# A change to a kernel

A Trainium2 kernel in raw Bass. Each change is traced through the code before it is run; then its result is given, and at the end why.

## The inputs

From the reference program:

~~~python
D_MODEL = 1024
BATCH = 1
SEQ = 256
DEPTH = 1
HEAD_DIM = 64
N_HEADS = 4
BRANCH_W = N_HEADS * HEAD_DIM
N_BRANCH = 4
Q_BLOCK = 128
CMP_BLOCK = 32
SEL_BLOCK = 64
SEL_TOPK = 16
NSA_WINDOW = 512
SWA_WINDOW = 128
SWA_KV_HEADS = 2
RET_CHUNK = 128
RMS_EPS = 1e-6
LN_EPS = 1e-5
NEG_INF = -1e30
TINY = 1e-30
FORCED_SCORE = 1e4
IN_WIDTHS = (
    BRANCH_W, 6 * HEAD_DIM, 3 * N_HEADS, BRANCH_W,
    BRANCH_W, SWA_KV_HEADS * HEAD_DIM, SWA_KV_HEADS * HEAD_DIM, BRANCH_W,
    BRANCH_W, BRANCH_W, BRANCH_W, BRANCH_W,
    BRANCH_W, BRANCH_W, BRANCH_W, BRANCH_W,
)
IN_W = sum(IN_WIDTHS)
IN_OFFSETS = tuple(int(v) for v in np.cumsum(IN_WIDTHS)[:-1])
DEPTH_2 = 2
N_A_LAYERS = DEPTH_2 // 2
N_B_LAYERS = DEPTH_2 - N_A_LAYERS
CONV_WIDTH = 31
DIFF_HEADS = 8
DIFF_HEAD_DIM = 64
DIFF_V_DIM = 2 * DIFF_HEAD_DIM
ROT_DIM = DIFF_HEAD_DIM // 4
ROPE_THETA = 500000.0
MEM_TOKENS = 256
MEM_HEADS = 4
MEM_HEAD_DIM = D_MODEL // MEM_HEADS
SUBLN_EPS = 1e-5
def setup_inputs(seed=0):
    out = dict(first_inputs(seed))
    for name, value in second_inputs(seed + 1).items():
        if name != "x":
            out[name + "_2"] = value
    return out
def setup_inputs(seed=0):
    import zlib
    import numpy as np
    out = dict(_drawn_inputs(seed))
    spreads = {}
    factors = {'b_ada': 3.063,
     'norm_g': 3.098,
     'cmp_pos': 8.0,
     'sink': 8.0,
     'norm_mix_2': 3.468,
     'norm_mem_2': 8.0,
     'norm_ffn_2': 3.117,
     'norm_final_2': 2.963,
     'conv_b_pw1_2': 5.93,
     'conv_ln_g_2': 2.907,
     'conv_ln_b_2': 5.5,
     'conv_b_pw2_2': 3.209,
     'kv_norm_2': 4.857,
     'diff_lambda_k1_2': 4.685,
     'diff_lambda_k2_2': 5.248,
     'diff_subln_g_2': 6.195}
    for name, (base, spread) in spreads.items():
        noise = np.random.default_rng([zlib.crc32(name.encode()), seed]).standard_normal(out[name].shape)
        drawn = base * np.exp(spread * noise) if base else spread * noise
        out[name] = jnp.asarray(drawn.astype(out[name].dtype))
    for name, factor in factors.items():
        out[name] = (out[name] * factor).astype(out[name].dtype)
    return out
~~~

## The kernel

This version passes the check below. Parts that the changes do not touch are left out, as marked.

~~~python
from contextlib import ExitStack
import numpy as np
import concourse.bass as bass
from concourse import mybir
F32 = mybir.dt.float32
F32R = mybir.dt.float32r
I32 = mybir.dt.int32
ALU = mybir.AluOpType
ACT = mybir.ActivationFunctionType
AX = mybir.AxisListType
P = 128
D = 1024
S = 256
NT = S // P
KT = D // P
# ... lines 16 to 27 left out
CK, CN = 4, 512
LINE = 256
# ... lines 30 to 62 left out
    first = np.zeros((P, FIRST_W), np.float32)
# ... lines 64 to 77 left out
    rows = np.arange(NH * NC)[:, None] // NC
# ... lines 79 to 82 left out
def chunks(w, tiles, cols, kind="turned"):
# ... lines 84 to 86 left out
    at = [(ada.shape[1] // 3 * i + q * S, S) for i in (1, 0)]
# ... lines 88 to 94 left out
def weight_plan(w):
    plan = []
    def add(m, *blocks, tiles=KT, kind="turned"):
        for cols in blocks:
            plan.extend(chunks(m, tiles, cols, kind))
    def square(m):
        for f in range(0, KT, CK):
            for c in range(0, D, CN):
                plan.append(chunks(m, KT, [(c, CN)])[f // CK])
    def even(m, tiles=KT, kind="turned"):
        add(m, *[[(c, CN)] for c in range(0, D, CN)], tiles=tiles, kind=kind)
# ... lines 106 to 108 left out
    add(w_in, [(W_C_Q, 512)], kind="still")
    add(w_in, [(W_C_V, 512)])
    gate = [chunk for n in range(2) for chunk in gate_modulation(ada, n)]
    add(w_in, [(W_B_Q, 384)], kind="still")
# ... lines 113 to 125 left out
    values = [chunk for c in range(0, D, CN) for chunk in chunks(w["mem_w_v_2"][0], KT, [(c, CN)])]
# ... lines 127 to 132 left out
    def memory_use(layer):
        even(w["mem_w_q_2"][layer], kind="still")
        square(w["mem_w_o_2"][layer])
    def feed(layer):
# ... lines 137 to 146 left out
        even(d, tiles=FT)
    plan.extend(values[2:])
    square(w["conv_w_pw2_2"][0])
# ... lines 150 to 157 stand in the diff
    feed(1)
    return plan
class At:
# ... lines 161 to 169 left out
        self.k, self.name, self.eng = k, name, eng
        self.n, self.met, self.last, self.chunk, self.logs, self.between, self.round = 0, {}, None, 0, False, None, 0
    def tells(self, sem, *events):
        self.n += 1
        self.last = At(self.name, self.n, sem, self.k.counted(sem, 1))
        self.mark(*events)
        return self.k.sem(sem), 1
# ... lines 177 to 181 left out
    def wait_ge(self, *events):
        if self.k.dry:
            return
        for e in events:
            at = self.k.told[e] if isinstance(e, (str, tuple)) else e
            if at is not None and self.met.get(at.line, 0) < at.n:
                self.eng.wait_ge(self.k.sem(at.sem), at.value)
                self.met[at.line] = at.n
class Ring:
    def __init__(self, name, tensors):
        self.name, self.tensors, self.at, self.keys = name, tensors, {}, []
    def take(self, key):
        if key not in self.at:
# ... lines 195 to 197 left out
    def of(self, key):
        return self.tensors[self.at.get(key, 0) % len(self.tensors)]
    def free(self, key):
        return ("free", self.name, key)
    def before(self, key):
        i = self.at.get(key, 0) - len(self.tensors)
        return self.free(self.keys[i]) if i >= 0 else None
class Operand:
    def __init__(self, name, parts, before=None):
        self.name, (self.high, self.low, *parts), self.before = name, parts, before
        self.parts = parts[0] if parts else None
    def ready(self, chunk):
        return ("ready", self.name, chunk)
    def taken(self, chunk):
        return ("taken", self.name, chunk)
    def free(self, chunk):
        return ("taken", self.before, chunk) if self.before else None
class Kernel:
    N_RAW, N_SPLIT = 4, 3
# ... lines 217 to 225 left out
        self.at = self.base
# ... lines 227 to 232 left out
    def sb(self, name, shape, dt=F32, at=None):
        n = -(-4 * int(np.prod(shape[1:])) // 32) * 32
        if at is None:
            at, self.at = self.at, self.at + n
            assert self.at <= self.limit, (name, self.at)
        return self.nc.alloc_sbuf_tensor_at(name, list(shape), dt, offset=at)
    def to_line(self):
        self.at += -self.at % LINE
    def pair(self, name, tiles, n=S, at=None):
        step = 4 * tiles * n
        return tuple(self.sb(f"{name}_{part}", [P, tiles, n], F32R, None if at is None else at + i * step)[:, :, :]
                     for i, part in enumerate(("high", "low")))
# ... lines 245 to 278 left out
        self.pe, self.vec, self.act, self.pool, self.sp = (
            Lane(self, name, eng) for name, eng in zip(("pe", "vec", "act", "pool", "sp"), engines))
    def layout(self):
        w = self.w
        self.limit = self.top - 4 * FIRST_W
        self.vector_cols = self.sb("vector_cols", [P, N_VECTOR_ROWS])
        self.to_line()
# ... lines 286 to 295 stand in the diff
        for slots, name, more in ((self.w_high, "w_high", HIGH_ROOM), (self.w_low, "w_low", LOW_ROOM)):
            for i in range(self.N_SPLIT):
                self.room(LINE // 4 - more)
# ... lines 299 to 307 stand in the diff
        self.room(432)
        self.vector_rows = self.sb("vector_rows", [N_VECTOR_ROWS, P])
        at, self.vcol = 0, {}
        for name, (*_, n) in VECTORS.items():
            self.vcol[name] = self.vector_cols[:, at:at + n]
# ... lines 313 to 318 left out
        self.product = Ring("product", [bank(f"product{i}") for i in range(4)])
        self.small = Ring("small", [bank(f"small{i}") for i in range(4)])
        common_end = self.at
        self.layout_condition()
        self.at = self.after_gate
        self.layout_branches()
        self.limit = (self.top - 8 * KT * S) // LINE * LINE
        self.mem_op = Operand("mem", self.pair("mem", KT, at=self.limit))
        self.at = common_end
# ... lines 328 to 334 stand in the diff
        self.gate = self.sb("gate", [P, D])
        self.after_gate = self.at
        self.c_row, self.cond_rows, self.cond_cols = self.sb("c_row", [KT, P]), self.sb("cond_rows", [3 * KT, P]), self.sb("cond_cols", [P, 3 * KT])
        self.scaled_x, self.first_diagonal = self.sb("scaled_x", [P, NT, D]), self.sb("first_diagonal", [P, NT, P])
        self.zeros = self.HN[:, 1, 0:P + S]
        self.whole = self.HN[:, 0, :].rearrange("p (k n) -> p k n", n=S)
# ... lines 341 to 357 left out
        self.merged = self.sb("merged", [P, NT, D])
# ... lines 359 to 380 left out
        self.at = after_kv
        self.vals, self.attended = self.sb("vals", [P, NT, D]), self.sb("attended", [P, NT, D])
        self.q_t, self.k_t = self.sb("q_t", [P, DH, S]), self.sb("k_t", [P, DH, S])
        self.diff_rings = self.ring("drows", 4, [P, 512]), self.ring("dturned", 2, [P, 512])
        self.at = after_kv
# ... lines 386 to 390 left out
        self.at = after_junk
# ... lines 392 to 432 left out
    while more or any(tasks or active for tasks, _, active in queues):
# ... lines 434 to 445 left out
def drain(gen):
    for _ in gen:
        pass
# ... lines 449 to 456 left out
def chunk_view(k, t, i):
    pieces, nk, _ = k.plan[i]
# ... lines 459 to 469 left out
        raw, (high, low) = raw_of(k, i), parts_of(k, i, j)
# ... lines 471 to 475 left out
    V, i = k.vec, k.whole_weights[name, n, first]
# ... lines 477 to 489 left out
    rows = k.gate if name == "gate" else k.gains[n // 2]
    return rows[:, n % 2 * CN:(n % 2 + 1) * CN]
def act_chunk(k):
    i = k.act.chunk
    k.act.chunk += 1
    act_split(k, i + k.N_SPLIT - 1)
def vec_chunk(k):
    i = k.vec.chunk
    k.vec.chunk += 1
    vec_split(k, i + k.N_SPLIT - 1)
def pe_block(k, key, x, tiles, items, order=None, inside={}, early={}):
# ... lines 501 to 508 left out
    for step, (first, part) in enumerate(order):
        i = pe.chunk
        high, low = parts_of(k, k.split[i], i % k.N_SPLIT)
# ... lines 512 to 538 left out
def pe_apart(k, key, ring, x):
# ... lines 540 to 542 left out
    for step, first in enumerate(range(0, KT, CK)):
        i = pe.chunk
        pe.chunk += 1
        high, low = parts_of(k, k.split[i], i % k.N_SPLIT)
# ... lines 547 to 560 left out
def pe_columns(k, key, x, tiles, inside={}, early={}):
    return pe_block(k, key, x, tiles, tokens(), None, inside, early)
def pe_square(k, key, x, inside={}):
    return pe_block(k, key, x, KT, [(2 * n + t, 0, t, 0, CN) for n in range(2) for t in range(NT)],
                    [(first, (2 * n, 2 * n + 1)) for first in range(0, KT, CK) for n in range(2)], inside)
def pe_turn(k, key, src, cols, *ready):
    bank = k.small.take(key)
# ... lines 568 to 571 left out
def turned_views(k, key, x, tile0, t, n=CK):
    at = slice(tile0, tile0 + n)
    hi, lo = (v[:, at, t * P:(t + 1) * P] for v in (x.high, x.low))
    return hi, lo, k.small.of(key)[:, 0:P * n].rearrange("p (k n) -> p k n", n=P)
def act_turn(k, key, x, tile0, t, n=CK, scale=1.0):
    hi, _, ps = turned_views(k, key, x, tile0, t, n)
    k.act.wait_ge(x.free(tile0 // CK), ("turned", key))
    k.act.eng.activation(hi, ps, ACT.Copy, scale=scale).then_inc(*k.act.tells("operand_high", ("operand high", key)))
def vec_turn(k, key, x, tile0, t, n=CK, scale=None):
    hi, lo, ps = turned_views(k, key, x, tile0, t, n)
    k.vec.wait_ge(x.free(tile0 // CK), ("turned", key), ("operand high", key))
    if scale is None:
        low = k.vec.eng.tensor_tensor(lo, ps, hi.bitcast(F32), ALU.subtract)
    else:
        low = k.vec.eng.scalar_tensor_tensor(lo, ps, scale, hi.bitcast(F32), ALU.mult, ALU.subtract)
    low.then_inc(*k.vec.tells("operand_low", x.ready(tile0 // CK), k.small.free(key)))
def pool_row(k, sem, dst, vector, *events):
    k.pool.eng.dma_start(dst, vector.rearrange("(a n) -> a n", a=1).broadcast_to((P, vector.shape[0]))).then_inc(*k.landed(sem, *events))
def pool_inverse_root(k, key, sums, width, eps, ready, scale=1.0):
    g, n = k.pool, sums.shape[1]
    mean, root = k.stat(("mean", key), n), k.stat(("root", key), n)
# ... lines 593 to 596 left out
    if scale != 1.0:
        g.wait_ge(g.last)
        g.eng.tensor_scalar(root, root, scale, None, ALU.mult).then_inc(*g.tells("roots", ("root", key)))
class Norm:
    def __init__(self, k, name, x=None, of=None):
        self.k, self.name, self.x, self.of = k, name, x, of or name
    def views(self, n, t):
        at = slice(n * CN, (n + 1) * CN)
        return self.k.X[:, t, at], self.k.HN[:, t, at], self.k.gains[0][:, at]
    def act(self, n, t):
        x, A, k = self.views(n, t)[0], self.k.act, self.k
# ... lines 608 to 611 left out
    def pool_finish(self):
# ... lines 613 to 619 left out
        g.eng.tensor_tensor(self.roots(), mean, k.half[:, 0:NT], ALU.pow).then_inc(*g.tells("roots", ("root", self.name)))
    def roots(self):
        return self.k.stat(("roots", self.name), NT)
    def root(self, t):
        return self.roots()[:, t:t + 1]
    def pe_turn(self, n, b):
        k, key = self.k, (self.name, n, b)
        bank = k.small.take(key)
# ... lines 628 to 633 left out
    def pe_behind(self, step, n, places):
        return {(step, at): lambda b=b: self.pe_turn(n, b) for b, at in enumerate(places)}
# ... lines 636 to 639 left out
    def act_turn(self, n):
        A = self.k.act
        for b in range(2):
            key = (self.name, n, b)
            A.wait_ge(self.x.free(n), ("turned", key))
            for hi, _, ps, gain in self.turned(n, b):
                A.eng.activation(hi, ps, ACT.Copy, scale=gain).then_inc(*A.tells("operand_high", ("operand high", key)))
# ... lines 647 to 649 left out
    def vec_turn(self, n):
        V = self.k.vec
        for b in range(2):
            key = (self.name, n, b)
            V.wait_ge(self.x.free(n), ("turned", key), ("operand high", key))
# ... lines 655 to 660 stand in the diff
        yield
def act_add_to_x(k, norm):
    for step in range(4):
        act_chunk(k)
        if step == 3:
            norm.act_turn(0)
            norm.act_squares(0)
        yield
def vec_add_to_x(k, key, norm):
    for step in range(4):
        if step == 3:
            for t in range(NT):
                vec_add(k, (key, t), ("products", key, 2), norm, 0, t)
        vec_chunk(k)
# ... lines 675 to 679 left out
def vec_add(k, bank, done, norm, n, t, scale=None, *ready):
    V, x, ps = k.vec, k.X[:, t, n * CN:(n + 1) * CN], k.product.of(bank)[:, :]
    V.wait_ge(done, *ready)
    if scale is None:
        add = V.eng.tensor_tensor(x, x, ps, ALU.add)
    else:
        add = V.eng.scalar_tensor_tensor(x, ps, scale, x, ALU.mult, ALU.add)
    add.then_inc(*V.tells("x_sums", ("x", norm.name, n, t), k.product.free(bank)))
ROWS = {"norm_g": 0, "shift": KT, "scale": 2 * KT}
# ... lines 689 to 696 left out
    at = 0
# ... lines 698 to 704 left out
    key, sums = ("columns", q), modulation_sums(k, "first", q)
    bank = k.small.take(key)
# ... lines 707 to 711 left out
    bank = k.small.take(("x", 0))
# ... lines 713 to 719 left out
    bank = k.small.take(("x", q))
# ... lines 721 to 728 left out
    for _ in range(n):
# ... lines 730 to 778 left out
    A, columns, key = k.act, k.stat(("columns", q), 4), ("x", q)
    at, of = slice(q % 2 * 2, q % 2 * 2 + 2), slice(2 * q, 2 * q + 2)
# ... lines 781 to 787 left out
    A = k.act
# ... lines 789 to 808 left out
def vec_first_columns(k, q):
    V, columns, ps = k.vec, k.stat(("columns", q), 4), k.small.of(("columns", q))
    gain, bias, scale = (k.cond_cols[:, ROWS[name] + 2 * q:ROWS[name] + 2 * q + 2] for name in ("norm_g", "shift", "scale"))
# ... lines 812 to 817 left out
    V, at, of = k.vec, slice(q % 2 * 2, q % 2 * 2 + 2), slice(2 * q, 2 * q + 2)
# ... lines 819 to 822 left out
    V = k.vec
# ... lines 824 to 839 left out
    at, n = FIRST[name]
# ... lines 841 to 843 left out
    at, end = FIRST[names[0]][0], sum(FIRST[names[-1]])
    k.pool.eng.dma_start(k.tables[:, at:end], k.w["first_constants"][:, at:end]).then_inc(*k.landed("load_" + names[0], *names))
def act_heads(k, key, b, dst, event, *ready):
    A, bank = k.act, k.product.of((key, b))[:, :].rearrange("p (j n) -> p j n", n=S)
    A.wait_ge(("products", key, 1), *ready)
    heads = dst[0:HD].rearrange("p (j i) n -> p i j n", i=2)
# ... lines 850 to 853 left out
    for step in range(2):
# ... lines 855 to 860 left out
def act_values(k, key, vt, zt, *ready):
    A, w_v, w_z, branch = k.act, vt.shape[-1], zt.shape[-1], key[0]
    for t in range(NT):
        bank = k.product.of((key, t))
# ... lines 865 to 867 left out
    A.logs = False
# ... lines 869 to 878 left out
    for step in range(2):
# ... lines 880 to 885 left out
    V, w_z, branch = k.vec, zt.shape[-1], key[0]
    for t in range(NT):
        bank, z = k.product.of((key, t)), zt[:, t, :]
# ... lines 889 to 898 left out
    for step in range(2):
# ... lines 900 to 903 left out
def vec_chunks(k, n):
    for _ in range(n):
        vec_chunk(k)
        yield
def pe_score_keys(k, key, q, kk, h, *ready):
    bank = k.small.take(key)
# ... lines 910 to 914 left out
    bank, vh, mm = k.small.take(key), slice(h * HD, (h + 1) * HD), k.pe.eng.matmul
# ... lines 916 to 921 left out
    A = k.act
# ... lines 923 to 926 left out
    V = k.vec
# ... lines 928 to 930 left out
    key, y = ("y", branch), k.y_ring.of(branch)
    bank = k.small.take(key)
# ... lines 933 to 936 left out
def turned_y_views(k, branch):
    x = k.y_op[branch]
    hi, lo = (v.rearrange("p k (t n) -> p t k n", t=NT) for v in (x.high, x.low))
    return x, hi, lo, k.small.of(("y", branch))[:, :].rearrange("p (t k n) -> p t k n", t=NT, n=P)
def act_turn_y(k, branch):
    x, hi, _, ps = turned_y_views(k, branch)
    k.act.wait_ge(x.free(0), ("turned", ("y", branch)))
    k.act.eng.activation(hi, ps, ACT.Copy).then_inc(*k.act.tells("operand_high", ("operand high", ("y", branch))))
def vec_turn_y(k, branch):
    x, hi, lo, ps = turned_y_views(k, branch)
# ... lines 947 to 952 left out
    A, key = k.act, ("gate", i, n)
    slot = k.sig.take(key)
    for step in range(2):
# ... lines 956 to 971 left out
    V, key, gate = k.vec, ("branch", i, n), ("gate", i, n)
# ... lines 973 to 975 left out
        at, g, bank = k.merged[:, t, n * CN:(n + 1) * CN], slot[:, t, :], k.product.of((key, t))[:, :]
        V.wait_ge(("products", key), gate)
        if i == ORDER[0]:
            V.eng.scalar_tensor_tensor(at, g, 1.0, bank, ALU.add, ALU.mult).then_inc(*V.tells("merged", k.product.free((key, t)), k.sig.free(gate)))
# ... lines 980 to 982 left out
            V.eng.tensor_tensor(at, at, g, ALU.add).then_inc(*V.tells("merged", ("merged", n, t), k.sig.free(gate)))
# ... lines 984 to 992 left out
    at, n = FIRST[name]
# ... lines 994 to 996 left out
    at, end = FIRST[names[0]][0], sum(FIRST[names[-1]])
# ... lines 998 to 1031 left out
    V, key, decay = k.vec, ("d", h), table(k, "decay", NH)
    bank, slot = k.small.of(key), k.rows.of(key)
# ... lines 1034 to 1039 left out
    V, y, g = k.vec, k.y_ring.of("d"), NT * NH
    o = y[:, :, :].rearrange("p t (h d) -> p (t h) d", d=HD)
    sums, mean, squares, root = (k.stat((s, "d"), g) for s in ("sums", "means", "squares", "root"))
# ... lines 1043 to 1059 left out
    pe, key, n, (rows, turned) = k.pe, ("c", h), S + P, k.stick_rings
# ... lines 1061 to 1063 left out
    sp, sums, after = turned.of(key), k.small.take(("c sums", h)), table(k, "after")
# ... lines 1065 to 1073 left out
    A, key, n, (rows, turned) = k.act, ("c", h), S + P, k.stick_rings
    bank, zt, sp = k.small.of(key)[:, 0:n], rows.of(key)[:, 0:n], turned.of(key)[:, 0:n]
    A.wait_ge(A.last, ("scores", key), rows.before(key))
    A.eng.activation(zt, bank, ACT.Copy, scale=HD ** -0.5).then_inc(*A.tells("sticks_act"))
    A.wait_ge(turned.before(key))
    A.eng.activation(sp, bank, ACT.Abs, scale=HD ** -0.5).then_inc(*A.tells("sticks_act", k.small.free(key)))
# ... lines 1080 to 1082 left out
        A.logs = True
    A.eng.activation(sp, sp, ACT.Exp, scale=-1.0).then_inc(*A.tells("sticks_act"))
    A.wait_ge(A.last)
    A.eng.activation(sp, sp, ACT.Ln, bias=1.0).then_inc(*A.tells("sticks_act", ("softplus", h)))
# ... lines 1087 to 1094 left out
    V, strict, key, n, (rows, turned) = k.vec, table(k, "strict"), ("c", h), S + P, k.stick_rings
# ... lines 1096 to 1104 left out
    bank = k.small.of(("c sums", h))
# ... lines 1106 to 1114 left out
    key, nk, pe = (name, heads[0], t), P * (t + 1), k.pe
# ... lines 1116 to 1519 left out
def pe_first_output(k):
    for n in range(D // CN):
        drain(pe_merge_branch(k, ORDER[-1], n))
    merged = {(n, at): lambda n=n, t=t: pe_turn_merged(k, n, t) for n, t, at in ((0, 0, 12), (0, 1, 20), (1, 0, 8), (1, 1, 16))}
    conv = {(1, 36 + 3 * (NT * h + t)): lambda h=h, t=t: pe_turn_conv(k, h, t) for h in range(2) for t in range(NT)}
# ... lines 1525 to 1597 left out
def pe_memory_keys(k, layer, inside=({}, {}), in_values=({}, {})):
    for n in range(D // CN):
        yield from pe_block(k, ("keys", layer, n), k.mem_op, KT, FEATURES, inside=inside[n])
    for n in range(D // CN):
        yield from pe_columns(k, ("values", layer, n), k.mem_op, KT, in_values[n])
def act_keys_out(k, layer, n):
    A, key = k.act, ("keys", layer, n)
    for b in range(2):
        A.wait_ge(A.last, ("products", key, 1))
        A.eng.activation(k.mem_keys[:, 4 * n + 2 * b:4 * n + 2 * b + 2, :], k.product.of((key, b))[:, :].rearrange("p (k n) -> p k n", n=S),
                         ACT.Copy).then_inc(*A.tells("memory_kv", ("mem keys", layer), k.product.free((key, b))))
def act_values_out(k, layer, n):
# ... lines 1610 to 1674 left out
def act_memory_exp(k, layer, h):
    A, key, scales = k.act, ("mem", layer, h), k.stat(("scales", layer), NT)
    s = k.rows.of(key)[:, :].rearrange("p (t n) -> p t n", t=NT)
    ps = k.small.of((key, "scores"))[:, :].rearrange("p (t n) -> p t n", t=NT)
# ... lines 1679 to 1718 left out
def act_attended(k, layer, h):
    hi, _, ps = attended_views(k, layer, h)
    k.act.wait_ge(("mixed", ("mem", layer, h)))
    k.act.eng.activation(hi, ps, ACT.Copy).then_inc(*k.act.tells("operand_high", ("attended high", layer, h)))
def vec_attended(k, layer, h):
    hi, lo, ps = attended_views(k, layer, h)
# ... lines 1725 to 1727 left out
def vec_memory_tops(k, layer, h):
    V, key = k.vec, ("mem", layer, h)
    k.rows.take(key)
    ps = k.small.of((key, "scores"))[:, :].rearrange("p (t n) -> p t n", t=NT)
# ... lines 1732 to 1779 left out
def pe_feed(k, layer):
# ... lines 1781 to 1790 left out
    for n in range(1, FULL):
        drain(pe_apart(k, ("ffn gate", layer, n), k.product, H))
        drain(pe_apart(k, ("ffn up", layer, n), k.small, H))
    drain(pe_block(k, ("ffn last", layer), H, KT, FEATURES))
# ... lines 1795 to 1806 left out
def act_feed(k, layer, beside=None):
# ... lines 1808 to 1814 left out
    def ups(n, nb):
        slot = k.mids.of((layer, n))
        for b in range(nb):
            f = CK * n + 2 * b
            A.wait_ge(("hidden", layer, f))
            A.eng.activation(k.hidden[layer].high[:, f:f + 2, :], mid_view(slot, b), ACT.Copy).then_inc(
# ... lines 1821 to 1831 left out
    for n in range(1, FULL):
# ... lines 1833 to 1835 left out
        act_chunk(k)
        act_chunk(k)
        gates(n, (0, 1))
        act_chunk(k)
        next(beside, None)
    act_chunk(k)
    ups(FULL - 1, 2)
    act_chunk(k)
    gates(FULL, (0,))
    ups(FULL, 1)
    after = k.norms["after", layer]
    for n in range(D // CN):
        for step in range(-(-FT // CK)):
# ... lines 1849 to 1854 stand in the diff
            for t in range(NT):
                act_last_squares(k, after, n, t)
        if n == 0:
            A.ended(("down", layer))
    A.wait_ge(*k.all_ended(("down", layer)), ("ffn end", layer))
def vec_feed(k, layer, beside=None):
    V, norm, beside = k.vec, k.norms["ffn", layer], iter(beside or ())
    two_roots = k.ffn_roots[:, :].unsqueeze(1).broadcast_to((P, 2, S))
    def gates(n, done, banks):
        slot = k.mids.take((layer, n))
        for b, bank in enumerate(banks):
            at, ps = mid_view(slot, b), k.product.of(bank)[:, :].rearrange("p (k n) -> p k n", n=S)
            V.wait_ge(V.last, done, k.mids.before((layer, n)))
            V.eng.tensor_tensor(at, ps, two_roots, ALU.mult).then_inc(*V.tells("scaled", ("scaled", layer, n, b), k.product.free(bank)))
    def ups(n, done, banks):
        slot = k.mids.of((layer, n))
        for b, bank in enumerate(banks):
            f, hidden = CK * n + 2 * b, k.hidden[layer]
            at, ps = mid_view(slot, b), k.product.of(bank)[:, :].rearrange("p (k n) -> p k n", n=S)
            hi, lo = hidden.high[:, f:f + 2, :], hidden.low[:, f:f + 2, :]
            V.wait_ge(done, ("gated", layer, n, b))
            V.eng.tensor_tensor(at, at, ps, ALU.mult).then_inc(*V.tells("hidden", ("hidden", layer, f), k.product.free(bank)))
            V.wait_ge(("hidden", layer, f), ("hidden high", layer, f))
            V.eng.tensor_tensor(lo, at, hi.bitcast(F32), ALU.subtract).then_inc(*V.tells("operand_low", hidden.ready(f // CK), k.mids.free((layer, n))))
    def add_parts(ring, key, f, dst, *ready):
        bank = ring.of((key, f))
        V.wait_ge(("products", key, f), *ready)
        V.eng.tensor_reduce(dst, bank[:, :].rearrange("p (i n) -> p n i", n=S), AX.X, ALU.add).then_inc(*V.tells("parts_added", ring.free((key, f))))
# ... lines 1883 to 1894 left out
    def ups_of_last(n):
# ... lines 1896 to 1905 left out
        for b in range(2):
            f, at = CK * n + 2 * b, mid_view(slot, b)
            V.wait_ge(("hidden", layer, f), ("hidden high", layer, f))
            V.eng.tensor_tensor(hidden.low[:, f:f + 2, :], at, hidden.high[:, f:f + 2, :].bitcast(F32), ALU.subtract).then_inc(
                *V.tells("operand_low", hidden.ready(f // CK), k.mids.free((layer, n))))
    for step in range(4):
# ... lines 1912 to 1915 left out
        if step == 1:
            for t in range(NT):
                V.wait_ge(("root", norm.name))
                V.eng.tensor_scalar(k.ffn_diagonal[:, t, :], k.ident, norm.root(t), None, ALU.mult).then_inc(
                    *V.tells("ffn_diagonal", ("ffn diagonal", layer)))
            V.wait_ge(("ffn roots", layer))
            V.eng.tensor_copy(k.ffn_roots[:, :], k.small.of(("ffn roots", layer))[:, 0:S]).then_inc(*V.tells("ffn_roots", k.small.free(("ffn roots", layer))))
# ... lines 1923 to 1927 left out
    for n in range(1, FULL):
# ... lines 1929 to 1932 left out
        vec_chunk(k)
        gates_scaled(n)
        vec_chunk(k)
# ... lines 1936 to 1938 left out
    vec_chunk(k)
    key = ("ffn last", layer)
    gates(FULL, ("products", key), [(key, 0)])
    ups(FULL, ("products", key), [(key, 1)])
    after = k.norms["after", layer]
    for n in range(D // CN):
        for step in range(-(-FT // CK)):
# ... lines 1946 to 1951 stand in the diff
            else:
                vec_last_add(k, (("down", layer, n), t), ("first tokens", layer) if n == 1 and t == 0 else ("products", ("down", layer, n)), after, n, t, norm)
        if n == 0:
            V.ended(("down", layer))
    V.wait_ge(*k.all_ended(("down", layer)), ("ffn end", layer))
def pool_feed(k, layer):
    k.norms["ffn", layer].pool_finish()
    if layer == 0:
        pool_lambda_and_rope(k)
    after = k.norms["after", layer]
    if not after.x:
        pool_row(k, "gain0", k.gains[0][:, :], k.w["norm_final_2"], "last gain")
    k.pool.ended(("down", layer))
    if not after.x:
        for t in range(NT):
# ... lines 1967 to 1970 left out
            k.pool.eng.tensor_tensor(after.root(t), mean, k.half[:, 0:1], ALU.pow).then_inc(*k.pool.tells("roots", ("last root", t)))
    k.pool.wait_ge(*k.all_ended(("down", layer)), ("ffn end", layer))
# ... lines 1973 to 1981 left out
def pool_conv(k):
    g = k.pool
    g.eng.dma_start(k.tap_rows[:, :], k.w["conv_w_dw_2"][0]).then_inc(*k.landed("load_taps", "tap rows"))
    g.wait_ge("conv gains free")
    pool_row(k, "gain1", k.gains[1][:, :], k.w["conv_b_pw2_2"][0], "conv b2")
    root = k.stat("ln root", NT)
    g.wait_ge(g.last, "ln variances")
    g.eng.tensor_tensor(root, root, k.half[:, 0:NT], ALU.pow).then_inc(*g.tells("roots", "ln root"))
    g.ended("conv")
    g.wait_ge(*k.all_ended("conv"))
# ... lines 1992 to 1995 left out
def pe_turn_variance(k):
    pe, bank = k.pe, k.small.take("ln variances")
    pe.wait_ge("ln variance", k.small.before("ln variances"))
    for t in range(NT):
        mm = pe.eng.matmul(bank[:, t:t + 1], k.variance[:, t * P:(t + 1) * P], k.ident[:, 0:1], start=t == 0, stop=True, skip_group_check=True)
    mm.then_inc(*pe.tells("ln_sums", "ln variances turned"))
def pe_spread_roots(k):
    pe, bank = k.pe, k.small.take("ln roots")
    pe.wait_ge("ln diagonal", k.small.before("ln roots"))
    pe.eng.matmul(bank[:, 0:S], k.ones, k.diag_root[:, :, :].rearrange("p t n -> p (t n)"), start=True, stop=True).then_inc(*pe.tells("spread", "ln roots"))
# ... lines 2006 to 2064 left out
def act_turn_conv(k):
    for t in range(NT):
        key = ("conv", 0, t)
        ps, whole = turned_conv(k, 0, t)
# ... lines 2069 to 2157 left out
def vec_conv(k):
# ... lines 2159 to 2166 left out
    for t in range(NT):
        key = ("conv", 1, t)
        ps, whole = turned_conv(k, 1, t)
# ... lines 2170 to 2233 left out
    root = k.stat("ln root", NT)
# ... lines 2235 to 2273 left out
def vec_lambda_and_rope(k):
# ... lines 2275 to 2309 left out
    V.eng.tensor_reduce(e, lrow[:, 0:2, :], AX.X, ALU.add).then_inc(*V.tells("lambda_sums", "lambda sums"))
    yield
    V.wait_ge("lambda exps")
    V.eng.tensor_tensor(k.neg_lam, e[:, 1:2], e[:, 0:1], ALU.subtract).then_inc(*V.tells("vec_steps"))
    V.wait_ge(V.last, "rope")
    V.eng.tensor_scalar(k.neg_lam, k.neg_lam, LAMBDA_INIT, None, ALU.subtract).then_inc(*V.tells("vec_steps"))
HALF_GROUPS = [([0, 1], 1), ([2, 3], 1), ([0, 1, 2, 3], 0)]
DIFF_GROUPS = [([h0 + h for h in heads], t) for h0 in (0, 4) for heads, t in HALF_GROUPS]
def pe_turn_heads(k, name, n, t):
    pe_turn(k, (name, n, t), k.attended[:, t, :], [n * CN + P * i for i in range(CK)], ("rotated", name, n, t))
    k.pe.mark((name, "turned"))
def act_turn_heads(k, name, dst, n, t):
    A, key = k.act, (name, n, t)
    A.wait_ge(("turned", key))
    A.eng.activation(dst[:, n * CK:n * CK + 4, t * P:(t + 1) * P], k.small.of(key)[:, :].rearrange("p (k n) -> p k n", n=P), ACT.Copy).then_inc(
        *A.tells("heads", (name, n), k.small.free(key)))
def act_to_heads(k, name, n, t, bank, done, *ready):
    A, dst = k.act, k.attended[:, t, n * CN:(n + 1) * CN]
    A.wait_ge(("root", "kv"), done, *ready)
    A.eng.activation(dst, k.product.of(bank)[:, 0:CN], ACT.Copy, scale=k.norms["after", 0].root(t)).then_inc(
        *A.tells("head_rows", ("rows", name, n, t), k.product.free(bank)))
def vec_rotate(k, name, n, t):
# ... lines 2332 to 2343 left out
    V.eng.tensor_tensor(r1, q4[:, 0], q4[:, 1], ALU.subtract).then_inc(*V.tells("vec_steps"))
    V.eng.tensor_tensor(r2, q4[:, 2], q4[:, 3], ALU.add).then_inc(*V.tells("rotated", ("rotated", name, n, t), k.rotated.free(key)))
def pool_differential(k):
    k.norms["after", 0].pool_finish()
# ... lines 2348 to 2353 left out
def pe_differential(k):
    pe = k.pe
    for step in pe_square(k, "w_k", k.H_kv, k.norms["after", 0].pe_behind(0, 1, WIDE_PLACES)):
# ... lines 2357 to 2375 stand in the diff
                yield
            next(project)
            yield
            next(project)
# ... lines 2380 to 2388 stand in the diff
            r = slice(c * HD, (c + 1) * HD)
            bank = k.small.take((key, c))
            pe.wait_ge(("q heads", heads[0] // 4), k.small.before((key, c)))
            for i, h in enumerate(heads):
                mm = pe.eng.matmul(bank[:, i * nk:(i + 1) * nk], k.q_t[r, h, t * P:(t + 1) * P], k.k_t[r, h, 0:nk],
# ... lines 2394 to 2398 left out
        pe.wait_ge(("differences", key), k.small.before((key, "turned")))
        for c in range(0, nh * nk, P):
            tr = pe.eng.transpose(bank[:, c:c + P], rows[:, c:c + P], k.ident)
# ... lines 2402 to 2408 stand in the diff
                mm = pe.eng.matmul(bank[:, i * P:(i + 1) * P], p[:, b * P:(b + 1) * P], k.vals[:, j, h * P:(h + 1) * P],
                                   start=b == 0, stop=True, skip_group_check=True)
        mm.then_inc(*pe.tells("mixed", ("mixed", key), k.turned.free(key)))
# ... lines 2412 to 2421 left out
    weave([group(*g) for g in DIFF_GROUPS] + [finish_half(0), finish_half(1)], filling, 4)
    pe.mark("differential end")
def act_differential(k):
    A = k.act
    for step in range(4):
        act_chunk(k)
# ... lines 2428 to 2463 stand in the diff
        rows_out(1)
        act_chunk(k)
        turn_queries(1)
# ... lines 2467 to 2474 stand in the diff
            yield
            out(k, 1, n)
        project = act_add_to_x(k, k.norms["mem", 1])
        for half in range(2):
# ... lines 2479 to 2481 left out
            yield
            next(project)
# ... lines 2484 to 2494 stand in the diff
        for c in range(2):
            s = k.rows.of((key, c))[:, :].rearrange("p (h n) -> p h n", n=nk)
# ... lines 2497 to 2506 left out
        A.wait_ge(("mixed", key))
        for i, h in enumerate(heads):
            A.eng.activation(k.attended[:, t, h * P:(h + 1) * P], k.small.of((key, "mixed"))[:, i * P:(i + 1) * P], ACT.Copy, scale=sum0[:, i:i + 1]).then_inc(
                *A.tells("attended", ("attended", heads[0] // 4), k.small.free((key, "mixed"))))
        told["groups"] += 1
    def finish_half(half):
# ... lines 2513 to 2516 left out
        for t in range(NT):
            act_turn(k, ("sub", half, t), k.H_att, half * CK, t, scale=k.vcol["subln_g"])
        told["halves"] += 1
        A.ended("subnorm")
    weave([group(*g) for g in DIFF_GROUPS] + [finish_half(0), finish_half(1)], filling, 4, True)
    A.wait_ge(*k.all_ended("subnorm"), "differential end")
def vec_differential(k):
    V = k.vec
    for step in range(4):
# ... lines 2526 to 2539 stand in the diff
                vec_chunk(k)
            if step:
                for t in range(NT):
                    vec_rotate(k, "q heads", n, t)
            if n:
                vec_chunk(k)
            yield
# ... lines 2547 to 2553 stand in the diff
                yield
            next(project)
            yield
            next(project)
            yield
# ... lines 2559 to 2565 stand in the diff
        rows = []
        for c in range(2):
            bank, s = k.small.of((key, c)), k.rows.take((key, c))[:, :].rearrange("p (h n) -> p h n", n=nk)
# ... lines 2569 to 2573 left out
            V.eng.tensor_reduce(top, s, AX.X, ALU.max).then_inc(*V.tells("vec_steps"))
# ... lines 2575 to 2591 left out
    def finish_half(half):
# ... lines 2593 to 2595 left out
        for t in range(NT):
# ... lines 2597 to 2601 left out
            V.eng.tensor_reduce(sums, sq.rearrange("p (h d) -> p h d", d=P), AX.X, ALU.add).then_inc(
                *V.tells("sub_sums", ("sub sums", half, t), k.rows.free(key)))
        yield
        for t in range(NT):
            o, root = k.attended[:, t, at].rearrange("p (h d) -> p h d", d=P), k.stat(("root", ("sub", half, t)), hs)
            V.wait_ge(("root", ("sub", half, t)))
            V.eng.tensor_tensor(o, o, root.unsqueeze(2).broadcast_to((P, hs, P)), ALU.mult).then_inc(*V.tells("sub_scaled", ("sub scaled", half, t)))
# ... lines 2609 to 2630 left out
def vec_last_add(k, bank, done, last, n, t, norm):
    V, x, ps = k.vec, last.views(n, t)[0], k.product.of(bank)[:, :]
# ... lines 2633 to 2650 left out
def sp_program(k):
# ... lines 2652 to 2656 left out
    values = None
    for i, (pieces, _, into) in enumerate(k.plan):
        if into == ("whole", 0):
            sp.eng.dma_start(k.common[:, rest], w["common_constants"][:, rest]).then_inc(*k.landed("load_common_rest", "common rest"))
        if into[0] == "whole":
# ... lines 2662 to 2665 left out
            values = i, n, slot[:, :, CN:2 * CN], pieces[1][0]
        else:
# ... lines 2668 to 2683 left out
            if values:
                of, n, dst, src = values
                sp.eng.dma_start(dst, src).then_inc(*k.landed(f"load_values{n}", ("weights", of, "values")))
                values = None
# ... lines 2688 to 2735 left out
~~~

## The check

Each version is built for the chip and then run in the instruction-level simulator with its race detector on. The run must end, and the outputs must be finite and agree with the reference within bounds. A version can fail by a data race, a semaphore race, a deadlock, NaN or inf, wrong values, a read of memory that it has not written, or a refusal by the build. The simulator fills memory that was never written with NaN and refuses most reads of bytes that still belong to an earlier tile. The race detector takes semaphore waits and drains, with what follows from them, as order. Queue order serves between TensorE's matmuls and transposes, except in the row-tile case below; on another engine it does not order a compute instruction's write after an earlier compute instruction's read, whatever the distance. It also counts as data races, when nothing orders them, two engines on one PSUM bank and 32-partition quadrant, reads included; two matmuls from different row tiles of one tiling mode into one bank and quadrant; and two Pool instructions in which different Q7 cores both read or both write the same 16 partitions, the cores being counted from each operand's start partition. A wait on an engine's compute instruction covers its earlier compute instructions. Most reads of SBUF or PSUM bytes last written under another tensor's name are refused, padding included.

## Change 1, to the kernel above

~~~diff
--- before.py
+++ after.py
@@ -150,8 +150,9 @@
     memory_use(0)
     feed(0)
     square(w["w_k_shared_2"])
-    square(w["w_v_shared_2"])
-    even(w["diff_w_q_2"][0])
+    for c in range(0, D, CN):
+        add(w["diff_w_q_2"][0], [(c, CN)])
+        add(w["w_v_shared_2"], [(c, CN)])
     memory(1)
     square(w["diff_w_o_2"][0])
     memory_use(1)
@@ -286,10 +287,10 @@
         self.whole_conv = self.sb("whole_conv", [P, KT, S], at=self.at + 4 * KT * S)
         parts = self.sb("H", [P, 2, KT, S], F32R)
         h = parts[:, 0, :, :], parts[:, 1, :, :], parts[:, :, :, :]
-        names = ["first", "merged", "conv", "ln", "mem0", "ffn0", "kv", "q", "att", "mem1", "ffn1"]
+        names = ["first", "merged", "conv", "ln", "mem0", "ffn0", "kv", "att", "mem1", "ffn1"]
         ops = {name: Operand(name, h, before) for before, name in zip([None, *names], names)}
-        self.H_first, self.H_merged, self.H_conv, self.H_ln, self.H_kv, self.H_q, self.H_att = (
-            ops[name] for name in ("first", "merged", "conv", "ln", "kv", "q", "att"))
+        self.H_first, self.H_merged, self.H_conv, self.H_ln, self.H_kv, self.H_att = (
+            ops[name] for name in ("first", "merged", "conv", "ln", "kv", "att"))
         self.H_mem, self.H_ffn = ([ops[f"{name}{layer}"] for layer in range(2)] for name in ("mem", "ffn"))
         self.w_raw = [self.sb(f"w_raw{i}", [P, CK * CN]) for i in range(self.N_RAW)]
         self.w_high, self.w_low, self.w_first, self.rooms, self.used, self.st = [], [], [], [], [], {}
@@ -299,9 +300,13 @@
                 if slots is self.w_high:
                     self.w_first.append(self.sb(f"w_first{i}", [P, CK * CN], at=self.at))
                 slots.append(self.sb(f"{name}{i}", [P, CK * CN + more], F32R))
-        self.X, self.HN = self.sb("X", [P, NT, D]), self.sb("HN", [P, NT, D])
+        self.X = self.sb("X", [P, NT, D])
+        queries_at = self.at
+        self.HN = self.sb("HN", [P, NT, D])
         self.gains_at = self.at
         self.gains = [self.sb(f"gain{i}", [P, D]) for i in range(2)]
+        self.H_q = Operand("q", self.pair("H_q", KT, at=queries_at))
+        assert queries_at % LINE == 0 and queries_at + 8 * KT * S == self.at
         self.common = self.sb("common", [P, COMMON_W])
         self.ident, self.ones, self.causal, self.invfreq, self.half = (
             self.common[:, at:at + n] for at, n in (COMMON[name] for name in ("ident", "ones", "causal", "invfreq", "half")))
@@ -328,7 +333,7 @@
         self.layout_second()
         self.norms = {
             ("mem", 0): Norm(self, "mem0", self.H_mem[0]), ("ffn", 0): Norm(self, "ffn0", self.H_ffn[0]), ("after", 0): Norm(self, "kv", self.H_kv),
-            ("q", 1): Norm(self, "q", self.H_q, "kv"), ("mem", 1): Norm(self, "mem1", self.H_mem[1]), ("ffn", 1): Norm(self, "ffn1", self.H_ffn[1]),
+            ("mem", 1): Norm(self, "mem1", self.H_mem[1]), ("ffn", 1): Norm(self, "ffn1", self.H_ffn[1]),
             ("after", 1): Norm(self, "final"),
         }
     def layout_condition(self):
@@ -655,6 +660,24 @@
             for hi, lo, ps, gain in self.turned(n, b):
                 V.eng.scalar_tensor_tensor(lo, ps, gain, hi.bitcast(F32), ALU.mult, ALU.subtract).then_inc(
                     *V.tells("operand_low", self.x.ready(n), self.k.small.free(key)))
+    def queries(self, n, b):
+        for j in range(2):
+            f = CK * n + 2 * b + j
+            q = self.k.H_q
+            yield q.high[:, f, :], q.low[:, f, :], self.k.small.of((self.name, n, b))[:, j * S:(j + 1) * S], self.k.vcol["q"][:, f:f + 1]
+    def act_turn_queries(self, n):
+        A = self.k.act
+        for b in range(2):
+            A.wait_ge(("turned", (self.name, n, b)))
+            for hi, _, ps, gain in self.queries(n, b):
+                A.eng.activation(hi, ps, ACT.Copy, scale=gain).then_inc(*A.tells("operand_high", ("queries high", n, b)))
+    def vec_turn_queries(self, n):
+        V = self.k.vec
+        for b in range(2):
+            V.wait_ge(("turned", (self.name, n, b)), ("queries high", n, b))
+            for hi, lo, ps, gain in self.queries(n, b):
+                V.eng.scalar_tensor_tensor(lo, ps, gain, hi.bitcast(F32), ALU.mult, ALU.subtract).then_inc(
+                    *V.tells("operand_low", self.k.H_q.ready(n), self.k.small.free((self.name, n, b))))
 WIDE_PLACES, NARROW_PLACES = (9, 13), (16, 24)
 def pe_add_to_x(k, key, x, norm, inside={}):
     for _ in pe_square(k, key, x, {**inside, **norm.pe_behind(3, 0, WIDE_PLACES)}):
@@ -1849,6 +1872,8 @@
             act_chunk(k)
             if n == 1 and step == 0 and after.x:
                 after.act_turn(0)
+            if n == 1 and step == 1 and after.x:
+                after.act_turn_queries(0)
         if n == 0 and after.x:
             after.act_squares(n)
         if not after.x:
@@ -1946,6 +1971,8 @@
             vec_chunk(k)
             if n == 1 and step == 0 and after.x:
                 after.vec_turn(0)
+            if n == 1 and step == 1 and after.x:
+                after.vec_turn_queries(0)
         for t in range(NT):
             if after.x:
                 vec_add(k, (("down", layer, n), t), ("products", ("down", layer, n)), after, n, t, norm.root(t), ("root", norm.name))
@@ -2357,19 +2384,23 @@
         if step == 3:
             for t in range(NT):
                 pe_turn_heads(k, "k heads", 0, t)
-    for step in pe_square(k, "w_v", k.H_kv, k.norms["q", 1].pe_behind(3, 0, (4, 8))):
-        if step == 0:
-            for t in range(NT):
-                pe_turn_heads(k, "k heads", 1, t)
     def turn_queries(n):
         for t in range(NT):
             pe_turn_heads(k, "q heads", n, t)
     def queries(n):
-        yield from pe_columns(k, ("w_q", n), k.H_q, KT, {(0, 15): lambda: turn_queries(0)} if n else k.norms["q", 1].pe_behind(0, 1, (4, 8)))
+        yield from pe_columns(k, ("w_q", n), k.H_q, KT)
+    def values(n):
+        yield from pe_columns(k, ("w_v", n), k.H_kv, KT, {(0, 17): lambda: turn_queries(n)})
+    for step in queries(0):
+        if step == 0:
+            for t in range(NT):
+                pe_turn_heads(k, "k heads", 1, t)
+    drain(values(0))
     told = {"groups": 0, "halves": 0}
     def fill():
         yield from queries(1)
-        yield from pe_memory_keys(k, 1, ({(0, 26): lambda: turn_queries(1)}, {}))
+        yield from values(1)
+        yield from pe_memory_keys(k, 1)
         project = pe_add_to_x(k, "diff out", k.H_att, k.norms["mem", 1])
         for half in range(2):
             while told["halves"] <= half:
@@ -2380,9 +2411,7 @@
             yield
         drain(project)
     filling = fill()
-    drain(queries(0))
-    next(filling)
-    pe.wait_ge(("k heads", 1), "diff values")
+    pe.wait_ge(("k heads", 1))
     def group(heads, t):
         nh, nk, key = len(heads), P * (t + 1), ("diff", heads[0], t)
         for c in range(2):
@@ -2402,7 +2431,7 @@
         tr.then_inc(*pe.tells("turned", ("turned", key), k.rows.free((key, 0))))
         yield
         bank, p = k.small.take((key, "mixed")), k.turned.of(key)
-        pe.wait_ge(("turned rows", key), k.small.before((key, "mixed")))
+        pe.wait_ge(("turned rows", key), ("diff values", heads[0] // 4), k.small.before((key, "mixed")))
         for i, h in enumerate(heads):
             for j in range(t + 1):
                 b = i * (t + 1) + j
@@ -2428,36 +2457,29 @@
         if step == 0:
             k.norms["after", 0].act_turn(1)
             k.norms["after", 0].act_squares(1)
+        if step == 1:
+            k.norms["after", 0].act_turn_queries(1)
         if step == 3:
             for t in range(NT):
                 act_turn_heads(k, "k heads", k.k_t, 0, t)
         if step >= 2:
             for t in range(NT):
                 act_to_heads(k, "k heads", step - 2, t, ("w_k", 2 * (step - 2) + t), ("products", "w_k", step))
-    for step in range(4):
-        act_chunk(k)
-        if step == 0:
-            for t in range(NT):
-                act_turn_heads(k, "k heads", k.k_t, 1, t)
-        if step == 3:
-            k.norms["q", 1].act_turn(0)
-        if step >= 2:
-            n = step - 2
-            for t in range(NT):
-                bank = ("w_v", 2 * n + t)
-                A.wait_ge(("root", "kv"), ("products", "w_v", step))
-                A.eng.activation(k.vals[:, t, n * CN:(n + 1) * CN], k.product.of(bank)[:, 0:CN], ACT.Copy, scale=k.norms["after", 0].root(t)).then_inc(
-                    *A.tells("diff_values", "diff values", k.product.free(bank)))
     def turn_queries(n):
         for t in range(NT):
             act_turn_heads(k, "q heads", k.q_t, n, t)
     def rows_out(n):
         for t in range(NT):
             act_to_heads(k, "q heads", n, t, (("w_q", n), t), ("products", ("w_q", n)), ("k heads", "turned"))
+    def values_out(n):
+        for t in range(NT):
+            bank = (("w_v", n), t)
+            A.wait_ge(("root", "kv"), ("products", ("w_v", n)))
+            A.eng.activation(k.vals[:, t, n * CN:(n + 1) * CN], k.product.of(bank)[:, 0:CN], ACT.Copy, scale=k.norms["after", 0].root(t)).then_inc(
+                *A.tells("diff_values", ("diff values", n), k.product.free(bank)))
     told = {"groups": 0, "halves": 0}
     def fill():
         act_chunk(k)
-        turn_queries(0)
         yield
         act_chunk(k)
         yield
@@ -2467,8 +2489,8 @@
         yield
         act_chunk(k)
         yield
-        act_keys_out(k, 1, 0)
-        for out, n in ((act_keys_out, 1), (act_values_out, 0), (act_values_out, 1)):
+        values_out(1)
+        for out, n in ((act_keys_out, 0), (act_keys_out, 1), (act_values_out, 0), (act_values_out, 1)):
             act_chunk(k)
             yield
             act_chunk(k)
@@ -2484,11 +2506,15 @@
             yield
         drain(project)
     act_chunk(k)
-    k.norms["q", 1].act_turn(1)
+    for t in range(NT):
+        act_turn_heads(k, "k heads", k.k_t, 1, t)
     act_chunk(k)
     rows_out(0)
+    act_chunk(k)
+    turn_queries(0)
+    act_chunk(k)
+    values_out(0)
     filling = fill()
-    next(filling)
     scale = HD ** -0.5
     def group(heads, t):
         nh, nk, key = len(heads), P * (t + 1), ("diff", heads[0], t)
@@ -2526,14 +2552,11 @@
         vec_chunk(k)
         if step == 0:
             k.norms["after", 0].vec_turn(1)
+        if step == 1:
+            k.norms["after", 0].vec_turn_queries(1)
         if step >= 2:
             for t in range(NT):
                 vec_rotate(k, "k heads", step - 2, t)
-    for step in range(4):
-        if step == 3:
-            k.norms["q", 1].vec_turn(0)
-        vec_chunk(k)
-    k.norms["q", 1].vec_turn(1)
     def queries(n):
         for step in range(2):
             if n == 0:
@@ -2547,7 +2570,7 @@
     told = {"groups": 0, "halves": 0}
     def fill():
         yield from queries(1)
-        yield from vec_chunks(k, 8)
+        yield from vec_chunks(k, 10)
         project = vec_add_to_x(k, "diff out", k.norms["mem", 1])
         for half in range(2):
             while told["halves"] <= half:
@@ -2559,7 +2582,7 @@
         drain(project)
     filling = fill()
     drain(queries(0))
-    next(filling)
+    drain(vec_chunks(k, 2))
     scale = HD ** -0.5
     def group(heads, t):
         nh, nk, key = len(heads), P * (t + 1), ("diff", heads[0], t)
~~~

### Trace

1. The hunks, in order.
- `weight_plan`: `square(w_v)` and `even(w_q)` (4 + 4 chunks) become q0, v0, q1, v1 of 2 chunks each.
- Operand names: "q" leaves the H chain, so "att" now follows "kv".
- Layout: `H_q` becomes a pair over HN and both gains.
- `norms`: `("q", 1)` is removed.
- `Norm`: `queries`, `act_turn_queries` and `vec_turn_queries` are added. They read the small banks `("kv", n, b)` and write `H_q`.
- `act_feed`/`vec_feed`: the queries turn for n = 0 is added at down n = 1, step 1.
- `pe_differential`: queries(0), values(0), then fill with queries(1), values(1) and the keys; the `"diff values"` wait becomes per half.
- `act_differential`: the turn for n = 1 at step 1, `values_out`, and a new chunk order.
- `vec_differential`: the same turn, 10 fill chunks, and 2 chunks before the groups.

2. Chunk counts. The plan holds w_k 4, q0 2, v0 2, q1 2, v1 2, and keys and values 8, which is 20. ACT: 4 in the loop, 4 before `fill`, then 4 + 4·2 = 12 in `fill`, total 20. Vector: 4, `queries(0)` 2, `vec_chunks(k, 2)` 2, `queries(1)` 2 and 10, total 20. PE: w_k 4, q0 2, v0 2, q1 2, v1 2, keys and values 8. All agree, and the matrices come in the order in which PE consumes them.

3. Layout. HN is 2·1024·4 = 8192 bytes and the gains are 2·4096 = 8192. The pair is 2·(4·8·256) = 16384 bytes, so `queries_at + 8 * KT * S == self.at` holds. No space is added. `high` covers HN and `low` covers gain0 and gain1. The printed later writer of the gains is `pool_row(k, "gain0", ...)` in the last feed. It comes after `pool_finish` of ffn 1, which rests on sums taken after the differential products, hence after PE read `H_q`. `conv b2` in gain1 belongs to the conv stage, before mem0. Users of `gains_at` are left out, so nothing is claimed about them.

4. Operand. `Operand("q", pair)` has `before` None and no `parts`; `mem_op` is built the same way and goes through `pe_columns` too. PE waits on `H_q.ready(n)`, told by `vec_turn_queries` after each write, and the low write itself waits on `("queries high", n, b)`. Both halves are therefore written before PE reads them. `f = CK*n + 2b + j` runs over 0..3 and 4..7, which covers all 8 tiles.

5. The head path for n = 0. ACT runs chunk, turn of k heads 1, chunk, `rows_out(0)`, chunk, `turn_queries(0)`, chunk, `values_out(0)`. PE turns q heads 0 at (0, 17) of values(0), waiting for `vec_rotate`. Vector rotates in step 1 of `queries(0)`, after splitting the chunk that values(0) step 0 needs. `rows_out(0)` waits on `("k heads", "turned")`, which PE marks after step 0 of queries(0). No cycle is found. Product banks rotate over 4: q0 takes two, v0 two, q1 reuses those of q0.

6. The second half. Groups of heads 4 to 7 need `("q heads", 1)` and `("diff values", 1)`, which come from the third and fourth steps of `fill`. Whether `weave` reaches them before those groups depends on its body, which is left out. This stays open and cannot carry the verdict.

7. Small banks during the new turns. Bank (kv, 0, 0) now has four readers: `act_turn(0)`, `vec_turn(0)`, `act_turn_queries(0)`, `vec_turn_queries(0)`. The free event is told again by the last of them, so PE's reuse is covered. The question is whether the readers are ordered among themselves, since two engines reading one bank and quadrant collide. The Trainium skill's PSUM page includes reads against reads, ScalarE with VectorE, and says that the error is raised without any stall.
- ACT `act_turn` reads first, and Vector waits on `("operand high", key)`: ordered.
- Vector's query read waits on `("queries high", n, b)`: ordered after ACT's query read.
- ACT's query read has only `A.wait_ge(("turned", (self.name, n, b)))`, a PE event from before all of these reads. Nothing names `vec_turn`'s read, which tells `x.ready(n)` and the small free.

8. Could an indirect wait cover it? Let s be the down chunk of n = 1, step 0. ACT at step 0: `act_chunk` (split s+2), `act_turn(0)`. At step 1: `act_chunk` (split s+3), then the query read. With `N_SPLIT = 3`, split s+3 reuses the slot of chunk s, so at most it needs PE to have finished chunk s and Vector to have split chunk s. The body of `act_split` is left out, but slot reuse asks for nothing later. Vector's queue at step 0 is `vec_chunk` (low of s+2), then `vec_turn(0)`. Its split of s lies two chunks earlier, so its completion says nothing about `vec_turn(0)`. PE in the down block reads the hidden operand, not `H_kv`; `ready(0)` of kv is first needed by w_k step 0, after the whole down block. A raw slot (`N_RAW = 4`) for s+3 needs only chunk s-1 released. None of these orders `vec_turn(0)` before ACT's read.

9. The same pair occurs in the differential. ACT at step 0 runs `act_turn(1)` and `act_squares(1)`; at step 1 it runs `act_chunk`, then `act_turn_queries(1)` on banks (kv, 1, 0) and (kv, 1, 1). Vector's `vec_turn(1)` comes after `vec_chunk` at step 0. PE's w_k order is K chunk 0 for steps 0 and 1, K chunk 4 for steps 2 and 3, so `ready(1)` of kv is first awaited at step 2. ACT at step 1 needs at most w_k step 0 finished. This pair is unordered too.

10. Could the reverse order hold, with Vector's `vec_turn` always after ACT's query read? Of ACT's events, `vec_turn` waits only on `("operand high", key)`. ACT's query writes mark a different event, `("queries high", n, b)`, so the earlier wait is met by `act_turn` alone. Neither direction is ordered. The operands span all 128 partitions, so all four quadrants of the bank are shared.

11. Weighing. The two unordered read pairs on banks (kv, n, b) hold on any timing and are met in the first feed, before the differential groups. The unseen `weave` risk is later and unproven. Layout, chunk counts and operand readiness close. The forecast is a PSUM bank conflict, reported as a data race between ACT's `act_turn_queries` and Vector's `vec_turn`.

Verdict before the run: it fails with a data race (chance of passing: 10 in 100).

### Result

The version failed with a data race.

~~~text
PsumBankConflict: PSUM bank conflict (core 0): DVE READ(small1) and the earlier Activation READ(small1) both use PSUM bank 5, partitions 0-31, and nothing orders them: the earlier instruction is Activation instruction #581 and engine DVE is only synchronized with Activation instructions through #576.
Prior Instruction I-6574 : ACT Activation out=[dt.float32r@H_q_high_75_set+256:[[2048, 128], [1, 256]]] in=[dt.float32@small1_set+256:[[512, 128], [1, 256]], 0, dt.float32@vector_cols_49_set+66:[[89, 128], [1, 1]], 0] func=ActivationFunctionType.Copy  update:S[operand_high]++1
Current Instruction I-6899 : DVE TensorScalarPtr wait:S[operand_high]>=49 out=[dt.float32r@H_51_set+2048:[[4096, 128], [1, 256]]] in=[dt.float32@small1_set:[[512, 128], [1, 256]], dt.float32@vector_cols_49_set+57:[[89, 128], [1, 1]], dt.float32@H_51_set:[[4096, 128], [1, 256]]] op0=AluOpType.mult reverse0=False op1=AluOpType.subtract reverse1=False apply_transpose=False is_tensor_scalar_addr=False is_scalar_tensor_tensor=True is_tensor_tensor_scan=False negate_second_output=False  update:S[operand_low]++1
~~~

## Trying a fix

Steps 7, 8 and 10 found this pair: the DVE read of `small1` is the first `vec_turn(0)` read, with low tile 0 at `H` offset 2048. Activation #581 (I-6574) is `act_turn_queries(0)` writing `H_q` tile 1, beyond #576. The mended method also serves step 9's pair.

~~~diff
--- before.py
+++ after.py
@@ -669,5 +669,5 @@
         A = self.k.act
         for b in range(2):
-            A.wait_ge(("turned", (self.name, n, b)))
+            A.wait_ge(("turned", (self.name, n, b)), self.x.ready(n))
             for hi, _, ps, gain in self.queries(n, b):
                 A.eng.activation(hi, ps, ACT.Copy, scale=gain).then_inc(*A.tells("operand_high", ("queries high", n, b)))
~~~

`self.x.ready(n)` is last told by the final write of `vec_turn(n)`, so ACT's query reads follow all of its bank reads, for both n. `vec_turn(n)` needs only ACT's earlier `act_turn(n)` and the chunk before it, so no cycle arises. No count or space changes. The remaining risks are the order in `weave` of the second-half groups and left-out users of HN or the gains; they are moderate. Chance of passing: 77 in 100.

The patched version deadlocked.

~~~text
DeadlockException: Deadlock detected!
simulate(): machine quiescent with 65 timeline(s) still parked — deadlock:
  core 0 I-479: parked on SemWait { wait: SyncWait { sync_type: semaphore, id: 127, ant_name: Some("weights_low"), wait_mode: sem_ge_imm, wait_value: Some(108), wait_reg: None }, receive_overhead_ns: 0 }
  core 0 I-7292: parked on DeviceAcquire { device: Engine { engine: PE, component: WAIT_STAGE }, role: OTHER, parts: DeviceParts { mask: 65535, mode: 0 } }
  core 0 I-7292: parked on SemWait { wait: SyncWait { sync_type: semaphore, id: 164, ant_name: Some("turned_rows"), wait_mode: sem_ge_imm, wait_value: Some(15), wait_reg: None }, receive_overhead_ns: 29 }
  core 0 I-7293: parked on DeviceAcquire { device: Engine { engine: PE, component: WAIT_STAGE }, role: OTHER, parts: DeviceParts { mask: 65535, mode: 0 } }
[cut]
~~~

### A second try, on top of the first

The PSUM race is gone and PE has reached a wait on `turned_rows` >= 15; another fault that the race hid now shows. The message is cut and names no ACT or Vector wait. The change removed `next(filling)` on PE, ACT and Vector, so the groups start one fill step sooner. Vector's `rotate` of q heads 1, second in its fill, needs `rows_out(1)`, which follows ACT's second yield. With the lead the rotate falls in the first woven step, without it in the second. PE gets no turned rows, and `weights_low` 108 never comes. A repair must restore that one-step lead on all three engines.

~~~diff
--- before.py
+++ after.py
@@ -2412,4 +2412,5 @@
         drain(project)
     filling = fill()
+    next(filling)
     pe.wait_ge(("k heads", 1))
     def group(heads, t):
@@ -2516,4 +2517,5 @@
     values_out(0)
     filling = fill()
+    next(filling)
     scale = HD ** -0.5
     def group(heads, t):
@@ -2584,4 +2586,5 @@
     drain(queries(0))
     drain(vec_chunks(k, 2))
+    next(filling)
     scale = HD ** -0.5
     def group(heads, t):
~~~

Each engine handles 9 chunks before the groups and 11 in the rest of the fill, still 20. Turning q heads 1 and `rows_out(1)` regain their earlier places relative to the groups, and `values_out(1)` stands where the first keys output stood. The fill is two steps longer than before the change, so `told["halves"]` may meet it elsewhere. With `weave` left out, that and the wait for the second values remain real risks. Chance of passing: 62 in 100.

The patched version passed the check.

The first run ended the PSUM conflict; the last run passed, on no chip. The first patch cures the race but orders slightly more than needed: bank b = 0 also waits for `vec_turn` on b = 1. The second gives up the change's later `fill` start. Its account rests on left-out `weave` and group lines; "must restore" on all three engines is unproven, as no hunk ran alone. `vec_turn(n)` does not need "only" ACT's work: `self.x.free(n), ("turned", key)` are PE's.

## Why change 1 failed

Two engines' accesses to one PSUM bank and quadrant that nothing orders conflict, even as two reads. That rule is in the message and the Trainium skill's PSUM page. Before the change each such bank had just the `act_turn` and `vec_turn` readers, joined by `("operand high", key)`.

The page measured error 1004 and mostly wrong data for overlapping ScalarE and VectorE reads, so a chip would be harmed whenever they coincide (this kernel on a chip: not run).

The second fault is one of program order. Each engine works through its queue in order, so a wait must not stand ahead of work that its own event depends on through another engine. Before the change, one step of `fill` ran ahead of the groups on PE, ACT and Vector. The runs bear out that the place of the fill steps among the groups matters. Which wait closed the cycle is not shown.

The trace in hindsight. The forecast was right. Steps 7 and 8 decided it: step 7 named the four readers of bank (kv, 0, 0) and the missing wait, and step 8 ruled out order through chunk slots or PE. Two details are false. Step 11 says that both pairs are met in the first feed, but the n = 1 pair lies in the differential's w_k steps, as step 9 says. Step 6 puts `("diff values", 1)` in the fourth step of `fill` at the latest, but in ACT's `fill`, which tells it, `values_out(1)` runs in the fifth. Neither bears on the verdict. Step 8 inferred the slot waits from `N_SPLIT` and `N_RAW`, since the body of `act_split` is left out; the message confirms the conclusion. Step 9's second pair was not reached by the failing run; the patched version orders it through the same wait. Step 6 rightly kept the order of `fill` and groups in `weave` open: with the race mended the kernel deadlocked, and giving `fill` its step ahead of the groups ended that. The deadlock message shows PE at `turned_rows`, so it does not show that the waits which step 6 names were the ones that failed.

To carry over. When a change adds another ScalarE or VectorE read of a PSUM bank that the other engine also reads, check that waits, direct or through other engines, order the new read with each of that engine's accesses to the same quadrant, whichever comes first. A wait for the matmul or transpose that filled the bank does not order the readers among themselves. When it also shifts filler steps against woven groups, trace the waits of every engine's queue again for a cycle.
